# A change to a kernel

A Trainium2 kernel in raw Bass. Each change is traced through the code before it is run; then its result is given, and at the end why.

## The inputs

From the reference program:

~~~python
D_MODEL = 1024
BATCH = 1
SEQ = 256
DEPTH = 1
GDN_HEADS = 8
GDN_HEAD_DIM = 128
GDN_WIDTH = GDN_HEADS * GDN_HEAD_DIM
SSD_HEADS = 16
SSD_HEAD_DIM = 64
SSD_WIDTH = SSD_HEADS * SSD_HEAD_DIM
SSD_GROUPS = 2
SSD_STATE = 128
BC_WIDTH = SSD_GROUPS * SSD_STATE
MIX_WIDTH = GDN_WIDTH + SSD_WIDTH
CONV_K = 7
CHUNK = 64
N_EXPERTS = 16
EXPERT_FF = 512
EC_FACTOR = 2
EPS = 1e-6
DT_MIN = 1e-3
DT_MAX = 0.1
CONV_CH = 3 * GDN_WIDTH + SSD_WIDTH + 2 * BC_WIDTH
GATE_CH = GDN_WIDTH + SSD_WIDTH
SCALAR_CH = 4 * GDN_HEADS + 2 * SSD_HEADS
PROJ_OUT = CONV_CH + GATE_CH + SCALAR_CH
F32 = jnp.float32
DEPTH_2 = 2
BLOCK = 128
NEG = -1e30
MLA_HEADS = 8
MLA_Q_RANK = 256
MLA_KV_RANK = 128
MLA_NOPE = 64
MLA_ROPE = 32
MLA_V = 64
MLA_WIDTH = MLA_HEADS * MLA_V
ROPE_THETA = 10000.0
SWA_HEADS = 8
SWA_KV_HEADS = 2
SWA_GROUP = SWA_HEADS // SWA_KV_HEADS
SWA_HEAD_DIM = 64
SWA_WINDOW = 128
SWA_WIDTH = SWA_HEADS * SWA_HEAD_DIM
SWA_KV_WIDTH = SWA_KV_HEADS * SWA_HEAD_DIM
N_BRANCH = 3
def setup_inputs(seed=0):
    out = dict(first_inputs(seed))
    for name, value in second_inputs(seed + 1).items():
        if name != "x":
            out[name + "_2"] = value
    return out
def setup_inputs(seed=0):
    import zlib
    import numpy as np
    out = dict(_drawn_inputs(seed))
    spreads = {}
    factors = {'conv_b': 3.408,
     'gdn_norm_w': 4.728,
     'ssd_D': 5.606,
     'ssd_norm_w': 3.967,
     'norm2_w': 3.921,
     'b_ada_2': 2.773,
     'g_q_2': 8.0,
     'g_kv_2': 3.103,
     'sink_2': 28.578,
     'lam_k1_2': 8.0,
     'lam_k2_2': 19.842,
     'lam_q2_2': 2.817,
     'g_sub_2': 3.165}
    for name, (base, spread) in spreads.items():
        noise = np.random.default_rng([zlib.crc32(name.encode()), seed]).standard_normal(out[name].shape)
        drawn = base * np.exp(spread * noise) if base else spread * noise
        out[name] = __import__('jax').numpy.asarray(drawn.astype(out[name].dtype))
    for name, factor in factors.items():
        out[name] = (out[name] * factor).astype(out[name].dtype)
    return out
~~~

## The kernel

This version passes the check below. Parts that the changes do not touch are left out, as marked.

~~~python
import math
from contextlib import ExitStack
import concourse.bass as bass
from concourse import mybir
import numpy as np
P = 128
F32 = mybir.dt.float32
F32R = mybir.dt.float32r
ALU = mybir.AluOpType
ACT = mybir.ActivationFunctionType
AX_X = mybir.AxisListType.X
EPS = 1e-6
T = 256
TT = T // P
D = 1024
DK = D // P
GH, GD = 8, 128
# ... lines 18 to 20 left out
CONV_CH = 3 * GH * GD + SH * SP_ + 2 * SG * P
CT = CONV_CH // P
GATE_CH = GH * GD + SH * SP_
# ... lines 24 to 30 left out
NE, CAP, FF = 16, 32, 512
EG = P // CAP
# ... lines 33 to 35 left out
HS, KVS, DS = 8, 2, 64
HD, DD = 4, 64
# ... lines 38 to 43 left out
BIAS_W = 3 * P
QT0, KT0, VT0, XT0, BT0, CT0 = 0, 8, 16, 24, 32, 34
PROJ = CONV_CH + GATE_CH + SCAL
BLK = 4096
RING = 5
COLW = 512
# ... lines 50 to 53 left out
V_GPRE = 3 * P + CT
V_GQ = V_GPRE + L2 * DK
V_GKV = V_GQ + L2 * 2
V_BADA = V_CB + CT
# ... lines 58 to 62 left out
        self.sem, self.names, self.n = sem, names.split(), 0
    def at(self, name, r=0):
        return r * len(self.names) + self.names.index(name) + 1
    def one(self, name):
        due = self.names[self.n % len(self.names)]
        assert due == name, (due, name)
        self.n += 1
        return 1
# ... lines 71 to 93 left out
def constants_attention():
# ... lines 95 to 104 left out
    far[:HS, :RELS] = np.where(np.abs(rel) <= WINDOW, 0, NEG)
# ... lines 106 to 108 left out
def stream_plan():
    plan = [("w_in", 0, 0, DK, n * COLW, COLW) for n in range((CONV_CH + GATE_CH) // COLW)]
    for l in range(L2):
        plan += [("w_ada_2", l, 0, DK, n * COLW, COLW) for n in range(3 * D // COLW)]
    for k in range(0, MT, DK):
        plan += [("w_out", 0, k, DK, half * COLW, COLW) for half in range(2)]
    for g in range(NE // EG):
        for e in range(g * EG, (g + 1) * EG, 2):
            plan += [(w, (e, e + 1), k, DK // 2, 0, FF) for w in ("w_gate", "w_up") for k in (0, DK // 2)]
        for e in range(g * EG, (g + 1) * EG, 2):
            plan += [("w_down", (e, e + 1), k, FF // P // 2, 0, D) for k in (0, FF // P // 2)]
    for l in range(L2):
        for b in range(3):
            section = [("w_in_2", l, 0, DK, c0, n) for c0, n in SECTIONS[b]]
            plan += section if b == 0 else section[1:]
            gate = [("w_in_2", l, 0, DK, GATES0 + b * D + c * COLW, COLW) for c in range(2)]
            latent = [("w_uq_2", l, 0, RQ // P, 0, HM * QK_M), ("w_ukv_2", l, 0, RKV // P, 0, HM * (NOPE + VM))]
            plan += gate[0:1] + latent + gate[1:] if b == 0 else gate
            if b < 2:
                plan.append(("w_in_2", l, 0, DK, *SECTIONS[b + 1][0]))
            plan.append((("w_o_mla_2", "w_o_swa_2", "w_o_diff_2")[b], l, 0, BRANCH // P, 0, D))
        plan += [("w_out_2", l, 0, DK, half * COLW, COLW) for half in range(2)]
    return plan
SPLIT = ("w_in_2", "w_o_mla_2", "w_o_swa_2", "w_o_diff_2", "w_out_2")
SECTIONS = [[(0, 512), (512, 416)], [(928, 512), (1440, 256), (1696, 512)],
            [(2208, 512), (2720, 512), (3232, 512), (3744, 512)]]
GATES0 = 4256
def hybrid_kernel(nc, A, out, scratch):
    plan = stream_plan()
# ... lines 138 to 144 stand in the diff
            return ctx.enter_context(nc.semaphore(name))
        def sb(name, *dims, where=None):
            return (where or ctx).enter_context(nc.sbuf_tensor(name, [P, *dims], F32))
        def twin(name, *dims, where=None):
# ... lines 149 to 151 left out
        bank = [ctx.enter_context(nc.psum_tensor(f"bank{i}", [P, 512], F32)) for i in range(8)]
        ring, ring_r = zip(*[twin(f"ring{i}", BLK) for i in range(RING - 1)])
        with ExitStack() as first:
            ring += (sb(f"ring{RING - 1}", BLK, where=first),)
# ... lines 156 to 159 left out
        xres = sb("xres", TT, D)
        xT, xT_r = twin("xT", DK, T)
        cols = sb("cols", 4 * P)
        eye = sb("eye", P)
        small = sb("small", 64)
# ... lines 165 to 168 left out
        w_r = sb("w_r", DK, NE)
        slots = sb("slots", CAP)
        n2_rows = sb("n2_rows", DK)
        with ExitStack() as st:
            tri = sb("tri", 6 + 2 * len(LEVELS) + 1, P, where=st)
            nmask_r, eye_r = (st.enter_context(nc.sbuf_tensor(n, [P, k, P], F32R)) for n, k in (("nmask_r", 4), ("eye_r", 1)))
            brow = sb("brow", NSC, where=st)
            arow = sb("arow", NSC, where=st)
            drow = sb("drow", SH, where=st)
            cT = sb("cT", CT, T, where=st)
            xnat = sb("xnat", TT, SH * SP_, where=st)
            bnat = sb("bnat", TT, SG * P, where=st)
            sz = sb("sz", TT, NSB, where=st)
            sa = sb("sa", TT, NSB, where=st)
            sl = sb("sl", TT, NSB, where=st)
            dt = sb("dt", TT, NSB, where=st)
            g = sb("g", TT, NSC, where=st)
# ... lines 186 to 188 left out
            ed = sb("ed", TT, NSC, where=st)
            beta = sb("beta", TT, 2 * GH, where=st)
            nbias = sb("nbias", TT, 2 * GH, where=st)
            bed = sb("bed", TT, 2 * GH, where=st)
            dted = sb("dted", TT, NSC, where=st)
            ntmp = sb("ntmp", 2, 512, where=st)
            late_all = sb("late", 4, 512, where=st)
            late = [late_all[:, i, :] for i in range(4)]
            with ExitStack() as s2:
                rows = sb("rows", 4, P, where=s2)
                wscal = sb("wscal", DK, SCAL, where=s2)
                acc = sb("acc", 4, T, where=s2)
                raw = sb("raw", 4, T + CONV_K - 1, where=s2)
            with ExitStack() as s2:
# ... lines 203 to 206 left out
            free = cT[:, VT0:BT0, :].rearrange("p a n -> p (a n)")
# ... lines 208 to 211 left out
            LT = ring[2][:].rearrange("p (h i n) -> p h i n", h=GH, i=4)
            qkd = ring[3][:].rearrange("p (h i n) -> p h i n", h=GH, i=4)
            nsq = [ring[3][:, i * 512:(i + 1) * 512] for i in range(8)]
            work4 = ring[RING - 1][:]
# ... lines 216 to 223 left out
            df = [t.rearrange("p (d j) n -> p d j n", d=2) for t in (tiles(8, 8), ring[2][:, 0:1024].rearrange("p (i n) -> p i n", i=8))]
            tm = [t.rearrange("p (d j) n -> p d j n", d=2) for t in (tiles(16, 8), ring[2][:, 1024:2048].rearrange("p (i n) -> p i n", i=8))]
            xw = [cT[:, KT0 + 2 * i:KT0 + 2 * i + 2, :].rearrange("p a n -> p (a n)") for i in range(4)]
            hst = [free[:, (24 + 4 * i) * P:(28 + 4 * i) * P] for i in range(2)]
            yint = late
            onat = knat
            ynat = vnat
            mixT = cT[:, 0:MT, :]
        post = ctx.enter_context(ExitStack())
# ... lines 233 to 238 stand in the diff
        with ExitStack() as st:
            xn2, xn2_r = twin("xn2", TT, D, where=st)
            with ExitStack() as s2:
                xn2_hi = s2.enter_context(nc.sbuf_tensor("xn2_hi", [P, TT, D], F32R))
            hid = sb("hid", 2, FF, where=st)
            hidT = sb("hidT", 2, FF, where=st)
            f_norm = sb("f_norm", D, where=st)
            aff = sb("aff", TT, NE, where=st)
# ... lines 247 to 251 left out
            posn = sb("posn", TT, NE, where=st)
            sel = w_hi_r[0][:, 0:TT * NE * CAP].rearrange("p (t n) -> p t n", t=TT)
            selw = w_hi[0][:, TT * NE * CAP:2 * TT * NE * CAP].rearrange("p (t n) -> p t n", t=TT)
            rel_c = w_hi[1][:, 0:P + 4 * T]
            table = w_hi[1][:, P + 4 * T:P + 6 * T]
# ... lines 257 to 263 stand in the diff
            stat = sb("stat", 16, where=st)
            assert nc.sbuf_bytes_remaining > 0
        with ExitStack() as st:
            y = sb("y", TT, D, where=st)
            xn3 = y
# ... lines 269 to 278 left out
            smx = sb("smx", TT, HS, where=st)
            ssum = sb("ssum", TT, HS, where=st)
            rr = sb("rr", TT, HS, where=st)
# ... lines 282 to 285 left out
            gs = sb("gs", TT, D, where=st)
# ... lines 287 to 292 left out
            with ExitStack() as s2:
# ... lines 294 to 296 left out
                qcT, kcT = qkT[:, 0:HD], qkT[:, HD:2 * HD]
                vc = qkT[:, 2 * HD:3 * HD].rearrange("p a n -> p (a n)").rearrange("p (t n) -> p t n", t=TT)
            assert nc.sbuf_bytes_remaining > 0
        TRI = dict(ones=tri[:, 1, :], fw=tri[:, 2, :], bw=tri[:, 3, :])
        gmask = {b: tri[:, 6 + 2 * i:8 + 2 * i, :] for i, b in enumerate(LEVELS)}
        own = tri[:, 6 + 2 * len(LEVELS), :]
        blocks, inverses = (nc.dram_tensor(n, (P, SQ * SQ), F32, kind="Internal").ap() for n in ("blocks", "inverses"))
# ... lines 304 to 310 stand in the diff
            + [("conv_w", V_CW + i * P, i * V_CW_TILE * CT, min(V_CW_TILE, CONV_K - i * V_CW_TILE) * CT) for i in range(3)] \
            + [("b_ada_2", V_BADA, 0, L2 * MODS), ("g_sub_2", V_GSUB, 0, L2), ("c_2", V_C, 0, DK)] \
            + [("g_pre_2", V_GPRE, 0, L2 * DK), ("g_q_2", V_GQ, 0, L2 * 2), ("g_kv_2", V_GKV, 0, L2)]
        N_ROWS = len(ROW_LOADS)
        ROWS_IN = [V_C + DK, V_CW_TILE * CT, V_CW_TILE * CT, V_GKV + L2 - 3 * P]
        N_SMALL = 1 + 2 * 2 + 1
        def parts(block):
            name, i, k0, nk, c0, n = block
            if isinstance(i, tuple):
                return [A[name][0, e].rearrange("(p k) n -> p (k n)", p=P)[:, k0 * n:(k0 + nk) * n] for e in i]
            return [A[name][i].rearrange("(k p) n -> p k n", p=P)[:, k0:k0 + nk, c0:c0 + n]]
        def arrived(n):
            return 16 * sum(len(parts(plan[m])) for m in range(n + 1) if slot[m] == slot[n])
        def block_free(n):
            if plan[n][0] in SPLIT:
                return hi_read, max(h for h, part in enumerate(parts_of) if part[0] == n) + 1
            return used, sum(block[0] not in SPLIT for block in plan[:n + 1])
# ... lines 328 to 330 left out
        for h, (n, i, m) in enumerate(parts_of):
            name, l, _, _, c0, w = plan[n]
# ... lines 333 to 341 left out
        def part_views(h):
            n, i, m = parts_of[h]
            nk, w = plan[n][3], plan[n][5]
            return [v[slot[n]][:, 0:nk * w].rearrange("p (k n) -> p k n", k=nk)[:, :, i * w // m:(i + 1) * w // m]
                    for v in (ring, ring_r)] + [homes[hi_home[h][0]][:, 0:nk * w // m].rearrange("p (k n) -> p k n", k=nk)]
# ... lines 347 to 350 left out
        front_act = Steps(sem("front_act"), "rms n0 n1 n2 n3 n4 n5 n6 n7 beta eg ed")
# ... lines 352 to 354 left out
        conv_pe = Steps(sem("conv_pe"), "pair")
# ... lines 356 to 362 left out
        norm_sq = Steps(sem("norm_sq"), "pair")
        norm_pe = Steps(sem("norm_pe"), "pair")
        norm_act = Steps(sem("norm_act"), "pair")
        norm_dve = Steps(sem("norm_dve"), "pair")
# ... lines 367 to 400 left out
        mixT_pe = Steps(sem("mixT_pe"), "bank")
# ... lines 402 to 406 left out
        pre_pe = Steps(sem("pre_pe"), "table b0 b1 b2 b3 b4 b5 b6 b7 b8 b9 b10 b11 g0 g1 g2 g3")
        pre_act = Steps(sem("pre_act"), "lam b0 b1 b2 b3 b4 b5 b6 b7 b8 b9 b10 b11")
        pre_dve = Steps(sem("pre_dve"), "table lam mod g0 g1 g2 g3")
        table_out, table_in = sem("table_out"), sem("table_in")
        rt_act = Steps(sem("rt_act"), "rms n0 n1 n2 n3 exp affT")
# ... lines 412 to 416 left out
        sw_dve = Steps(sem("sw_dve"), "bank")
        ex_pe = Steps(sem("ex_pe"), "gate up hT y0 y1")
        ex_act = Steps(sem("ex_act"), "silu hT y1")
        ex_dve = Steps(sem("ex_dve"), "h y0")
# ... lines 421 to 423 left out
        ln_act = Steps(sem("ln_act"), "n0 n1 n2 n3")
# ... lines 425 to 427 left out
        xs_dve, os_dve = Steps(sem("xs_dve"), "x0 x1 x2 x3 y0 y1 y2 y3"), Steps(sem("os_dve"), "bank")
# ... lines 429 to 484 left out
        def _(sp):
            sp.dma_start(xres[:], A["x"][0].rearrange("(t p) d -> p t d", p=P)).then_inc(load_x, 16)
# ... lines 487 to 497 left out
            for n, (name, _, _, nk, _, w) in enumerate(plan):
                if slot[n] in slot[:n]:
                    sp.wait_ge(*block_free(max(m for m in range(n) if slot[m] == slot[n])))
                if n == n1:
                    sp.wait_ge(mix_ssd.sem, 1)
                for i, src in enumerate(parts(plan[n])):
# ... lines 504 to 506 left out
                    sp.dma_start(dst, src).then_inc(landed[slot[n]], 16)
# ... lines 508 to 521 left out
        def _(pe):
            taken = [0]
            def take(name):
# ... lines 525 to 529 left out
                pe.wait_ge(landed[slot[n]], arrived(n))
# ... lines 531 to 552 left out
            def mm(o, lhsT, rhs, start=True, stop=True):
                return release(nc.tensor.matmul(o, lhsT, rhs, start=start, stop=stop))
# ... lines 555 to 579 left out
            def conv_tiles(pair, w, j):
                b = pair % 4
                if pair >= 4:
                    pe.wait_ge(conv_in.sem, 2 * (pair - 4) + 2)
# ... lines 584 to 587 left out
                last.then_inc(conv_pe.sem, conv_pe.one("pair"))
# ... lines 589 to 623 left out
            def kq_decay(h):
                if h == 0:
                    pe.wait_ge(conv_in.sem, CT)
# ... lines 627 to 644 left out
            def nat_bank(i):
                dst, t0, t, q = NAT[i]
                b = i % 4
                if i == 0:
                    pe.wait_ge(conv_out.sem, CT)
# ... lines 650 to 696 left out
            for r in range(GH // 2):
# ... lines 698 to 750 left out
                    last.then_inc(p_.sem, p_.one("S"))
                for s in range(2):
                    h = 2 * r + s
                    p_, d_, a_ = gdn_pe[s], gdn_dve[s], gdn_act[s]
                    pe.wait_ge(a_.sem, a_.at("S", r))
# ... lines 756 to 758 left out
                    for i, (c, d) in enumerate(SECOND):
                        last = mm(q4(D_[s], i), cT[:, QT0 + h, c * P:(c + 1) * P], LT[:, h, 2 + i, :])
# ... lines 761 to 779 left out
            for gi in range(SG):
                for c in range(TT):
                    last = mm(q4(bank[0], 2 * gi + c), cT[:, BT0 + gi, c * P:(c + 1) * P], cT[:, CT0 + gi, c * P:(c + 1) * P])
# ... lines 783 to 806 left out
            for u in range(8):
# ... lines 808 to 815 left out
                else:
                    pe.wait_ge(ssds_act.sem, v + 1)
                    mm(bank[7][:], cT[:, CT0 + v // 2, (1 - sd) * P:(2 - sd) * P], hst[v % 2]
# ... lines 819 to 849 left out
            for b in range(4):
                if b == 0:
                    pe.wait_ge(rt_dve.sem, rt_dve.at("xn"))
                for j in range(4):
                    k, t = 2 * b + j // 2, j % 2
                    last = tr(q4(bank[b], j), xn2[:, t, k * P:(k + 1) * P])
# ... lines 856 to 858 left out
            for t in range(TT):
                for k in range(DK):
                    last = mm(bank[4][:, t * NE:(t + 1) * NE], xT[:, k, t * P:(t + 1) * P], w_r[:, k, :], k == 0, k == DK - 1)
            last.then_inc(rt_pe.sem, rt_pe.one("logits"))
            pe.wait_ge(rt_dve.sem, rt_dve.at("aff"))
            for t in range(TT):
                last = tr(bank[5][0:NE, t * P:(t + 1) * P], aff[:, t, :])
            last.then_inc(rt_pe.sem, rt_pe.one("affT"))
            pe.wait_ge(rt_dve.sem, rt_dve.at("mask"))
            for t in range(TT):
                last = tr(bank[4][:, t * NE:(t + 1) * NE], seqs[0:NE, t * P:(t + 1) * P])
            last.then_inc(rt_pe.sem, rt_pe.one("posn"))
            pe.wait_ge(load_att, 16 * N_ATT)
            mm(bank[5][0:HS + HD, :], relb[0:BUCKETS, :], rel_c[0:BUCKETS, P:P + 2 * T]).then_inc(pre_pe.sem, pre_pe.one("table"))
# ... lines 873 to 878 left out
                    last = mm(bank[k % 4][:], xn2_r[:, t, k::DK], sel[:, t, :], False, t == TT - 1)
                last.then_inc(gat_pe.sem, 1)
            def select_weights():
                for i in range(2):
                    for j in range(4):
# ... lines 884 to 898 stand in the diff
                for i in range(4):
                    l, half = i // 2, i % 2
                    if i == 1:
                        pe.wait_ge(pre_act.sem, pre_act.at("b10"))
# ... lines 903 to 907 left out
                    last.then_inc(pre_pe.sem, pre_pe.one(f"g{i}"))
            pe.wait_ge(gat_act.sem, DK)
            for gi in range(NE // EG):
                if gi:
                    pe.wait_ge(ex_dve.sem, ex_dve.at("h", gi - 1))
                for pair in range(2):
                    for o, name in ((0, "w_gate"), (1, "w_up")):
                        for k0 in range(0, DK, DK // 2):
                            w = take(name)
                            for k in range(DK // 2):
                                for i in range(2):
                                    j = 2 * pair + i
                                    e = gi * EG + j
# ... lines 921 to 932 stand in the diff
                    last = tr(q4(bank[2], j), hid[:, gi % 2, j::FF // P])
                last.then_inc(ex_pe.sem, ex_pe.one("hT"))
                pe.wait_ge(ex_act.sem, ex_act.at("hT", gi))
                if gi:
                    pe.wait_ge(ex_dve.sem, ex_dve.at("y0", gi - 1))
                    pe.wait_ge(ex_act.sem, ex_act.at("y1", gi - 1))
                for pair in range(2):
                    for k0 in range(0, FF // P, 2):
                        w = take("w_down")
                        for half in range(2):
                            for k in range(2):
                                for i in range(2):
                                    j = 2 * pair + i
                                    at = (k0 + k) * P + j * CAP
                                    last = mm(bank[4 + half][j * CAP:(j + 1) * CAP, :], hidT[:, gi % 2, at:at + CAP],
                                              w[:, 2 * i + k, half * 512:(half + 1) * 512], k0 + k == 0, k0 + k == FF // P - 1)
# ... lines 949 to 960 stand in the diff
            def at(pair, *index):
                return [v[index] for v in pair]
            every = slice(None)
            def job_bank(ahead=0):
# ... lines 965 to 1098 left out
                            last.then_inc(tq_pe.sem, tq_pe.one("bank"))
# ... lines 1100 to 1183 left out
                        last.then_inc(ot_pe.sem, ot_pe.one("bank"))
# ... lines 1185 to 1206 left out
                        last.then_inc(yt_pe.sem, yt_pe.one("bank"))
# ... lines 1208 to 1226 left out
        def _(act):
            n_chain = [0]
            def link(ins):
                n_chain[0] += 1
                ins.then_inc(act_chain, 1)
                act.wait_ge(act_chain, n_chain[0])
            def f(o, i, fn, scale=1.0, bias=0.0, **kw):
                return nc.scalar.activation(o, i, fn, scale=scale, bias=bias, **kw)
            def split_hi(h, most=99):
                for q in range(hi_done.n, min(2 * h + 2, 2 * len(parts_of), hi_done.n + most)):
                    n = parts_of[q // 2][0]
                    raw_, _, hi = piece(q)
                    if q % 2 == 0:
                        act.wait_ge(landed[slot[n]], arrived(n))
# ... lines 1241 to 1243 left out
                        elif home == "q0":
                            act.wait_ge(*block_free(max(m for m in range(n2) if slot[m] == RING - 1)))
                        if plan[n][0] == "w_out_2" and home == "q0":
                            act.wait_ge(un_V.sem, 8 * (3 * plan[n][1] + 3))
                        if home == "g":
                            act.wait_ge(bo_dve.sem, 12 * plan[n][1])
                    f(hi, raw_, ACT.Copy).then_inc(hi_done.sem, hi_done.one("piece"))
# ... lines 1251 to 1255 left out
            rms(small[:, 0:2], small[:, 2:4], D).then_inc(front_act.sem, front_act.one("rms"))
# ... lines 1257 to 1271 left out
            f(sl[:], sa[:], ACT.Ln, bias=1.0).then_inc(front_sl, 1)
            def conv_silu(n):
# ... lines 1274 to 1277 left out
                f(cT[:, n, :], acc[:, n % 4, :], ACT.Silu).then_inc(conv_out.sem, 1)
            def squares(i):
                act.wait_ge(conv_out.sem, 2 * i + 2)
                f(nsq[i], cT[:, 2 * i:2 * i + 2, :].rearrange("p a n -> p (a n)"), ACT.Square).then_inc(norm_sq.sem, 1)
# ... lines 1282 to 1290 left out
            for n in range(CT):
# ... lines 1292 to 1299 left out
                f(acc[:, i, :], raw[:, i, 0:T], ACT.Identity, scale=cols[:, V_CW + n:V_CW + n + 1],
                  bias=cols[:, V_CB + n:V_CB + n + 1]).then_inc(conv_tap0.sem, 1)
# ... lines 1302 to 1311 left out
            for n in range(CT - 3, CT):
# ... lines 1313 to 1317 left out
            def nat_copy(i):
# ... lines 1319 to 1324 left out
                f(o, v, ACT.Copy).then_inc(nat_out.sem, 1)
            act.wait_ge(front_dve.sem, front_dve.at("done"))
            for h in range(GH):
# ... lines 1328 to 1330 left out
                for c in range(TT):
                    for d in range(2):
                        i = 2 * c + d
                        last = f(E[h % 2][:, i, :], bank[2 + h % 2][:, i * P:(i + 1) * P], ACT.Exp,
                                 bias=nbias[:, c, d * GH + h:d * GH + h + 1])
# ... lines 1336 to 1344 left out
            for r in range(GH // 2):
# ... lines 1346 to 1348 left out
                def rows_out(n):
                    act.wait_ge(ada_pe.sem, ada_pe.at("rows", n))
                    f(ntmp[:, n % 2, :], bank[6][:], ACT.Copy).then_inc(ada_act.sem, ada_act.one("rows"))
                rows_out(3 * r)
                rows_out(3 * r + 1)
                for s, h, p_, d_, a_, o_ in each():
                    act.wait_ge(p_.sem, p_.at("X5", r))
                    f(X[s], bank[1 + 3 * s][:].rearrange("p (i n) -> p i n", i=4), ACT.Copy).then_inc(a_.sem, a_.one("X5"))
                rows_out(3 * r + 2)
                for s, h, p_, d_, a_, o_ in each():
                    act.wait_ge(p_.sem, p_.at("Y6", r))
                    f(Y[s], bank[2 + 3 * s][:].rearrange("p (i n) -> p i n", i=4), ACT.Copy).then_inc(a_.sem, a_.one("Y6"))
                for s, h, p_, d_, a_, o_ in each():
                    act.wait_ge(d_.sem, d_.at("us", r))
                    f(U[s][:, 0:2, :], bank[6 + s][:, 0:2 * P].rearrange("p (i n) -> p i n", i=2), ACT.Copy
                      ).then_inc(a_.sem, a_.one("u"))
                for s, h, p_, d_, a_, o_ in each():
                    act.wait_ge(p_.sem, p_.at("S", r))
                    f(LT[:, h, 2:4, :], bank[3 * s][:, 0:2 * P].rearrange("p (i n) -> p i n", i=2), ACT.Copy
                      ).then_inc(a_.sem, a_.one("S"))
                for s, h, p_, d_, a_, o_ in each():
                    act.wait_ge(p_.sem, p_.at("Q2", r))
                    for i, (c, d) in enumerate(((1, 0), (0, 1))):
                        last = f(QS[s][:, c, :], bank[6 + s][:, i * P:(i + 1) * P], ACT.Copy,
# ... lines 1373 to 1376 left out
            for t in range(TT):
                for h in range(GH):
                    last = f(cT[:, h, t * P:(t + 1) * P], onat[:, t, h * GD:(h + 1) * GD], ACT.Square,
                             accum_out=small[:, 8 + t * GH + h:9 + t * GH + h])
            link(last)
            r_ = small[:, 8:8 + TT * GH]
            link(f(r_, r_, ACT.Ln, scale=1.0 / GD, bias=EPS))
            f(r_, r_, ACT.Exp, scale=-0.5).then_inc(mix_act.sem, mix_act.one("gdn"))
            def mix_copy(i):
                act.wait_ge(mixT_pe.sem, i + 1)
                b = bank[i % 4 if i >= 4 else 0]
                if i < 4:
                    f(mixT[:, 2 * i:2 * i + 2, :], b[:].rearrange("p (a n) -> p a n", a=2), ACT.Copy,
                      scale=cols[:, V_GDN:V_GDN + 1]).then_inc(mixT_act.sem, 1)
                else:
                    for j in range(2):
                        v = V_SSD + 2 * (i - 4) + j
                        last = f(mixT[:, 2 * i + j, :], b[:, j * T:(j + 1) * T], ACT.Copy, scale=cols[:, v:v + 1])
                    last.then_inc(mixT_act.sem, 1)
            for u in range(8):
                act.wait_ge(ssd_min_pool.sem, u + 1)
                f(df[u % 2], df[u % 2], ACT.Exp).then_inc(ssd_act.sem, 1)
                if u % 2 == 0:
                    act.wait_ge(ssds_pe.sem, ssds_pe.at("h", u // 2))
                    f(hst[u // 2 % 2], bank[7][:], ACT.Copy).then_inc(ssds_act.sem, 1)
# ... lines 1402 to 1405 left out
            r_ = small[:, 24:24 + TT * SG]
# ... lines 1407 to 1410 left out
            for t in range(TT):
                link(f(xn2[:, t, :], xres[:, t, :], ACT.Square, accum_out=small[:, t:t + 1]))
            rms(small[:, 0:2], small[:, 2:4], D).then_inc(rt_act.sem, rt_act.one("rms"))
            for b in range(4):
                act.wait_ge(rt_pe.sem, rt_pe.at(f"x{b}"))
                for j in range(2):
                    k = 2 * b + j
                    last = f(xT[:, k, :], bank[b][:, j * T:(j + 1) * T], ACT.Copy, scale=cols[:, V_N2 + k:V_N2 + k + 1])
# ... lines 1419 to 1422 left out
            f(affT[0:NE, :], bank[5][0:NE, 0:T], ACT.Copy).then_inc(rt_act.sem, rt_act.one("affT"))
            for k in range(DK):
                act.wait_ge(gat_pe.sem, k + 1)
                f(xsT[:, k, :], bank[k % 4][:], ACT.Copy, scale=n2_rows[:, k:k + 1]).then_inc(gat_act.sem, 1)
            act.wait_ge(pre_dve.sem, pre_dve.at("lam"))
            f(lsum[:], lsum[:], ACT.Exp).then_inc(pre_act.sem, pre_act.one("lam"))
# ... lines 1429 to 1449 stand in the diff
                split_hi(read[0] + n)
                read[0] += n
            def do_job(job):
                act.wait_ge(pj_pe.sem, pj_act.n + 1)
# ... lines 1454 to 1457 left out
            def ln_squares(l, t):
# ... lines 1459 to 1462 left out
                link(f(xn3[:, t, :], xres[:, t, :], ACT.Square, accum_out=small[:, t:t + 1]))
                rms(small[:, t:t + 1], small[:, 2 + t:3 + t], D).then_inc(ln_rms.sem, ln_rms.one(f"t{t}"))
            def ln_copies(l, t):
                for i in range(2):
                    act.wait_ge(ln_pe.sem, ln_pe.at(f"x{2 * t + i}", l))
                    for j in range(4):
                        k = 4 * i + j
                        last = f(xT[:, k, t * P:(t + 1) * P], bank[2 * t + i][:, j * P:(j + 1) * P], ACT.Identity,
                                 scale=s_col[:, l, k:k + 1], bias=modc[:, l * MODS + k:l * MODS + k + 1])
                    last.then_inc(ln_act.sem, ln_act.one(f"n{2 * t + i}"))
            def latent_squares(t):
                act.wait_ge(pj_act.sem, pj_act.n)
                for i, (lo, n) in enumerate(((0, RQ), (RQ, RKV))):
                    last = f(tmp[:, 0, 0:n], cqkv[:, t, lo:lo + n], ACT.Square, accum_out=stat3[:, 2 * i + t:2 * i + t + 1])
# ... lines 1477 to 1482 left out
            for l in range(L2):
                for b in range(3):
# ... lines 1485 to 1507 left out
                    if b == 0:
                        act.wait_ge(mp_pe.sem, mp_pe.at("c0", l))
                        for i in range(2):
                            v = V_GQ + 2 * l + i
                            last = f(cqT[:, i, :], bank[0][:, i * T:(i + 1) * T], ACT.Copy, scale=cols[:, v:v + 1])
                        last.then_inc(mp_act.sem, mp_act.one("c0"))
                        act.wait_ge(mp_pe.sem, mp_pe.at("c1", l))
                        f(cqT[:, 2, :], bank[1][:, 0:T], ACT.Copy, scale=cols[:, V_GKV + l:V_GKV + l + 1]
                          ).then_inc(mp_act.sem, mp_act.one("c1"))
                        for dst, widths in ((qm, ((0, 512), (512, 256))), (kvm, ((0, 512), (512, 512)))):
                            for t in range(TT):
                                for lo, n in widths:
                                    do_job((0, 0, 0, 0, [(dst[:, t, lo:lo + n], 0, n, ACT.Copy, 1.0)]))
                        for i in range(8):
                            act.wait_ge(tq_pe.sem, 8 * l + i + 1)
                            dst = qmT if i < 4 else kmT
                            f(dst[0:QK_M, 2 * (i % 4):2 * (i % 4) + 2, :], bank[i % 2][0:QK_M, :].rearrange("p (a n) -> p a n", a=2),
                              ACT.Copy).then_inc(tq_act.sem, tq_act.one("bank"))
# ... lines 1526 to 1530 left out
                    def token_extras(t):
# ... lines 1532 to 1535 left out
                        elif b == 2:
                            act.wait_ge(to_dve.sem, to_dve.at("ss", r))
                            rms(rr[:, t, 0:HD], rr[:, t, 0:HD], 2 * DD).then_inc(to_act.sem, to_act.one("t"))
# ... lines 1539 to 1549 left out
                    for it in range(UNITS + 1):
                        if it < UNITS:
# ... lines 1552 to 1557 left out
                            for m in range(2):
                                src = bank[u % 2][:, m * T:(m + 1) * T] if b == 0 else prob[:, u % 2, m, :]
                                last = f(prob[:, u % 2, m, :], src, ACT.Exp, scale=SCALE_M if b == 0 else 1.0,
                                         bias=nmx[:, u % 2, m:m + 1], accum_out=ssum[:, t, 2 * i + m:2 * i + m + 1])
# ... lines 1562 to 1568 left out
                        if it >= 1:
# ... lines 1570 to 1574 left out
                            f(probT[:, u % 2, 0:w_], bank[2 + u % 2][:, 0:w_], ACT.Copy).then_inc(un_pT.sem, un_pT.one("unit"))
# ... lines 1576 to 1589 left out
                          scale=g_sub[:, l:l + 1] if b == 2 else 1.0).then_inc(ot_act.sem, ot_act.one("bank"))
# ... lines 1591 to 1600 left out
                      ).then_inc(yt_act.sem, yt_act.one("bank"))
# ... lines 1602 to 1621 left out
        def _(dve):
            n_chain = [0]
            def link(ins):
                n_chain[0] += 1
                ins.then_inc(dve_chain, 1)
                dve.wait_ge(dve_chain, n_chain[0])
# ... lines 1628 to 1854 left out
            sq = cT[:, KT0:KT0 + DK, :].rearrange("p (c a) n -> p c (a n)", c=TT)
# ... lines 1856 to 1859 left out
            r_ = small[:, 24:24 + TT * SG]
# ... lines 1861 to 1868 left out
            for half in range(2):
                dve.wait_ge(out_pe.sem, half + 1)
                for t in range(TT):
                    v = xres[:, t, half * COLW:(half + 1) * COLW]
# ... lines 1873 to 1875 left out
            inverse(small[:, 2:4])
            for t in range(TT):
                last = ts(xn2[:, t, :], xres[:, t, :], small[:, 2 + t:3 + t], None, ALU.mult)
# ... lines 1879 to 1881 left out
            link(nc.vector.tensor_copy(xn2_hi[:], xn2[:]))
            dve.wait_ge(rt_pe.sem, rt_pe.at("x3"))
            tt(xn2_r[:], xn2[:], xn2_hi[:].bitcast(F32), ALU.subtract)
            dve.wait_ge(rt_pe.sem, rt_pe.at("logits"))
            lg = bank[4][:, 0:TT * NE].rearrange("p (t e) -> p t e", t=TT)
            te = [P, TT, NE]
# ... lines 1888 to 1895 left out
            for i in range(CAP // 8):
                dst = work if i % 2 == 0 else affT
                link(nc.vector.max(best[0:NE, :], src[0:NE, :]))
                link(nc.vector.match_replace(dst[0:NE, :], best[0:NE, :], src[0:NE, :], -1.0))
                src = dst
            link(ts(work[0:NE, :], src[0:NE, :], 0.0, None, ALU.is_lt))
            link(nc.vector.tensor_tensor_scan(seqs[0:NE, :], ones_t[0:NE, :], work[0:NE, :], 0.0, ALU.mult, ALU.add))
            tt(seqs[0:NE, :], seqs[0:NE, :], work[0:NE, :], ALU.mult).then_inc(rt_dve.sem, rt_dve.one("mask"))
# ... lines 1904 to 1907 left out
            tec = [P, NE, CAP]
            for t in range(TT):
                sv = sel[:, t, :].rearrange("p (e c) -> p e c", e=NE)
                link(tt(sv, posn[:, t, :].unsqueeze(2).to_broadcast(tec), slots[:].unsqueeze(1).to_broadcast(tec), ALU.is_equal))
                last = tt(selw[:, t, :].rearrange("p (e c) -> p e c", e=NE), sv.bitcast(F32), aff[:, t, :].unsqueeze(2).to_broadcast(tec),
                          ALU.mult)
            last.then_inc(rt_dve.sem, rt_dve.one("sel"))
            dve.wait_ge(pre_pe.sem, pre_pe.at("table"))
            n = HS + HD
            tt(table[0:n, :], bank[5][0:n, :], rel_c[0:n, P + 2 * T:P + 4 * T], ALU.add
# ... lines 1918 to 1922 left out
            dve.wait_ge(pre_act.sem, pre_act.at("lam"))
# ... lines 1924 to 1930 left out
            for i in range(2):
                dve.wait_ge(sw_pe.sem, i + 1)
                nc.vector.tensor_copy(selwT[:, 2 * i:2 * i + 2, :], bank[6 + i][:].rearrange("p (a n) -> p a n", a=2)
                                      ).then_inc(sw_dve.sem, 1)
            for gi in range(NE // EG):
                dve.wait_ge(ex_pe.sem, ex_pe.at("up", gi))
# ... lines 1937 to 1950 stand in the diff
                v = xres[:, t, half * 512:(half + 1) * 512]
                last = tt(v, v, bank[i][:], ALU.add)
                if half:
                    last.then_inc(cmb_dve.sem, cmb_dve.one(f"h{t}"))
            split_lo(0)
            dve.wait_ge(cmb_act.sem, 1)
            inverse(small[:, 2:4])
            dve.wait_ge(load_moe, 16 * N_MOE)
            dve.wait_ge(cmb_dve.sem, cmb_dve.at("h1"))
            for t in range(TT):
                stt(out=xres[:, t, :], in0=xres[:, t, :], scalar=small[:, 2 + t:3 + t], in1=f_norm[:], op0=ALU.mult,
# ... lines 1962 to 1976 left out
            def normed_tokens(l, t):
                dve.wait_ge(ln_rms.sem, ln_rms.at(f"t{t}", l))
                inverse(small[:, 2 + t:3 + t])
                ts(xn3[:, t, :], xres[:, t, :], small[:, 2 + t:3 + t], None, ALU.mult).then_inc(ln_dve.sem, ln_dve.one(f"xn{t}"))
            def split_tokens(l, t):
                for i in range(2):
                    dve.wait_ge(ln_act.sem, ln_act.at(f"n{2 * t + i}", l))
                    k, n = slice(4 * i, 4 * i + 4), slice(t * P, (t + 1) * P)
                    split(xT[:, k, n], xT_hi[:, k, n], xT_r[:, k, n], xs_dve, f"x{2 * t + i}")
# ... lines 1986 to 1992 left out
            for l in range(L2):
                for b in range(3):
# ... lines 1995 to 2020 left out
                    def maxima(u):
# ... lines 2022 to 2027 left out
                        if b:
# ... lines 2029 to 2031 left out
                            bv = bias[:, 2 * i:2 * i + 2, w0:w0 + T] if b == 1 else \
                                bias[:, HS + i:HS + i + 1, w0:w0 + T].to_broadcast([P, 2, T])
# ... lines 2034 to 2055 left out
                    def token_out(t):
# ... lines 2057 to 2063 left out
                        if b == 2:
                            link(nc.vector.tensor_copy(o, bank[4 + t][:]))
                            link(tt(tmp[:, 0, :], o, o, ALU.mult))
                            nc.vector.tensor_reduce(rr[:, t, 0:HD], tmp[:, 0, :].rearrange("p (h n) -> p h n", h=HD), AX_X, ALU.add
                                                    ).then_inc(to_dve.sem, to_dve.one("ss"))
                            dve.wait_ge(to_act.sem, to_act_at[n_b] + t + 1)
                            ov = o.rearrange("p (h n) -> p h n", h=HD)
                            inverse(rr[:, t, 0:HD])
                            link(tt(ov, ov, rr[:, t, 0:HD].unsqueeze(2).to_broadcast([P, HD, P]), ALU.mult))
# ... lines 2073 to 2148 left out
        def _(pool):
            n_chain = [0]
            def link(ins):
                n_chain[0] += 1
                ins.then_inc(pool_chain, 1)
                pool.wait_ge(pool_chain, n_chain[0])
# ... lines 2155 to 2232 left out
            pool.dma_start(scratch[0:HS + HD, :], table[0:HS + HD, :]).then_inc(table_out, 16)
            pool.wait_ge(table_out, 16)
            pool.dma_start(strips[:], bass.AP(tensor=scratch.tensor, offset=0, ap=[[1, P], [2 * T, HS + HD], [1, BIAS_W]])
                           ).then_inc(table_in, 16)
# ... lines 2237 to 2268 left out
~~~

## The check

Each version is built for the chip and then run in the instruction-level simulator with its race detector on. The run must end, and the outputs must be finite and agree with the reference within bounds. A version can fail by a data race, a semaphore race, a deadlock, NaN or inf, wrong values, a read of memory that it has not written, or a refusal by the build. The simulator fills memory that was never written with NaN and refuses most reads of bytes that still belong to an earlier tile.

## Change 1, to the kernel above

~~~diff
--- before.py
+++ after.py
@@ -138,7 +138,7 @@
     parts_of = [(n, i, -(-k * w // HI)) for n, (name, _, _, k, _, w) in enumerate(plan) if name in SPLIT
                 for i in range(-(-k * w // HI))]
     n1, n2 = (next(n for n, block in enumerate(plan) if block[0] == name) for name in ("w_gate", "w_in_2"))
-    slot = [n % 2 if n < n1 else (n - n1 + 2) % RING if n < n2 else (n - n2) % (RING - 1) for n in range(len(plan))]
+    slot = [n % 2 if n < n1 else RING if n == n1 else (n - n1 + 1) % RING if n < n2 else (n - n2) % (RING - 1) for n in range(len(plan))]
     ctx = ExitStack()
     with ctx:
         def sem(name):
@@ -233,6 +233,7 @@
         rot = sb("rot", TT, ROPE, where=post)
         g_post = sb("g_post", L2, D, where=post)
         bias = sb("bias", HS + HD, BIAS_W, where=post)
+        ring += (bias[:].rearrange("p h n -> p (h n)"),)
         s_col = sb("s_col", L2, DK, where=post)
         sink = sb("sink", L2, HS, where=post)
         nlam = sb("nlam", L2, where=post)
@@ -257,7 +258,7 @@
             xsT = sb("xsT", DK, NE * CAP, where=st)
             selwT = sb("selwT", NE // EG, T, where=st)
             strips = sb("strips", HS + HD, BIAS_W, where=st)
-            ysb = strips[:].rearrange("p h n -> p (h n)")[:, 0:NE // EG * D].rearrange("p (g n) -> p g n", g=NE // EG)
+            ysb = [xn2[:, t, :] for t in range(TT)] + [xT[:, t * DK // 2:(t + 1) * DK // 2, :].rearrange("p k n -> p (k n)") for t in range(TT)]
             relb = sb("relb", HS + HD, where=st)
             lam = sb("lam", 4, L2, DD, where=st)
             lsum = sb("lsum", 2, L2, where=st)
@@ -304,7 +305,7 @@
         def block_rows(v, d, q):
             return bass.AP(tensor=v.tensor, offset=(d * 64 + q * 16) * SQ * SQ, ap=[[SQ, SQ], [SQ * SQ, GH * TT], [1, SQ]])
         load_x, load_eye, load_tri, load_rows, load_small = map(sem, ("load_x", "load_eye", "load_tri", "load_rows", "load_small"))
-        landed = [sem(f"landed{i}") for i in range(RING)]
+        landed = [sem(f"landed{i}") for i in range(RING + 1)]
         used = sem("used")
         ROW_LOADS = [("norm1_w", V_N1, 0, DK), ("norm2_w", V_N2, 0, DK), ("ssd_norm_w", V_SSD, 0, DK),
                      ("gdn_norm_w", V_GDN, 0, 1), ("conv_b", V_CB, 0, CT)] \
@@ -884,15 +885,15 @@
                         gi, t = 2 * i + j // 2, j % 2
                         last = tr(q4(bank[6 + i], j), selw[:, t, gi * P:(gi + 1) * P])
                     last.then_inc(sw_pe.sem, 1)
-            def bias_strips():
-                pe.wait_ge(table_in, 16)
-                for h in range(HS + HD):
-                    if h == 1:
-                        pe.wait_ge(sw_dve.sem, 1)
-                    if h >= 2:
-                        pe.wait_ge(pre_act.sem, pre_act.at(f"b{h - 2}"))
-                    mm(bank[3 + 3 * (h % 2)][:, 0:BIAS_W], rel_c[:, 0:P], strips[:, h, :]
-                       ).then_inc(pre_pe.sem, pre_pe.one(f"b{h}"))
+            def bias_strip(h):
+                if h == 0:
+                    pe.wait_ge(table_in, 16)
+                if h == 1:
+                    pe.wait_ge(sw_dve.sem, 1)
+                if h >= 2:
+                    pe.wait_ge(pre_act.sem, pre_act.at(f"b{h - 2}"))
+                nc.tensor.matmul(bank[3 + 3 * (h % 2)][:, 0:BIAS_W], rel_c[:, 0:P], strips[:, h, :], start=True, stop=True
+                                 ).then_inc(pre_pe.sem, pre_pe.one(f"b{h}"))
             def modulation_gates():
                 pe.wait_ge(pre_dve.sem, pre_dve.at("mod"))
                 pe.wait_ge(sw_dve.sem, 2)
@@ -921,12 +922,13 @@
                                     last = mm(bank[o][j * CAP:(j + 1) * CAP, :], xsT[:, k0 + k, e * CAP:(e + 1) * CAP],
                                               w[:, i * (DK // 2) + k, :], k0 + k == 0, k0 + k == DK - 1)
                             block_read()
+                            if gi == 1:
+                                bias_strip(4 * pair + 2 * o + k0 // (DK // 2))
                         if pair:
                             last.then_inc(ex_pe.sem, ex_pe.one(("gate", "up")[o]))
                     if gi == 0 and pair == 0:
                         select_weights()
-                        bias_strips()
-                if gi == 0:
+                if gi == 2:
                     modulation_gates()
                 pe.wait_ge(ex_dve.sem, ex_dve.at("h", gi))
                 for j in range(4):
@@ -949,12 +951,14 @@
                             if pair and k0:
                                 last.then_inc(ex_pe.sem, ex_pe.one(f"y{half}"))
                         block_read()
+                        if gi == 1:
+                            bias_strip(8 + 2 * pair + k0 // 2)
             pe.wait_ge(ex_dve.sem, ex_dve.at("y0", 3))
             pe.wait_ge(ex_act.sem, ex_act.at("y1", 3))
             for i in range(4):
                 t, half = i // 2, i % 2
                 for gi in range(NE // EG):
-                    last = mm(bank[i][:], selwT[:, gi, t * P:(t + 1) * P], ysb[:, gi, half * 512:(half + 1) * 512],
+                    last = mm(bank[i][:], selwT[:, gi, t * P:(t + 1) * P], ysb[gi][:, half * 512:(half + 1) * 512],
                               gi == 0, gi == NE // EG - 1)
                 last.then_inc(cmb_pe.sem, 1)
             xs, os_ = [xT_hi[:], xT_r[:]], [oT_hi[:], oT_r[:]]
@@ -1429,21 +1433,28 @@
             def bias_out(h):
                 act.wait_ge(pre_pe.sem, pre_pe.at(f"b{h}"))
                 f(bias[:, h, :], bank[3 + 3 * (h % 2)][:, 0:BIAS_W], ACT.Copy).then_inc(pre_act.sem, pre_act.one(f"b{h}"))
-            for h in range(HS + HD):
-                bias_out(h)
             for gi in range(NE // EG):
+                if gi == 1:
+                    for h in range(6):
+                        bias_out(h)
                 act.wait_ge(ex_pe.sem, ex_pe.at("gate", gi))
                 if gi >= 2:
                     act.wait_ge(ex_pe.sem, ex_pe.at("hT", gi - 2))
                 f(hid[:, gi % 2, :], bank[0][:], ACT.Silu).then_inc(ex_act.sem, ex_act.one("silu"))
+                if gi == 1:
+                    for h in (6, 7):
+                        bias_out(h)
                 act.wait_ge(ex_pe.sem, ex_pe.at("hT", gi))
                 f(hidT[:, gi % 2, :], bank[2][:], ACT.Copy).then_inc(ex_act.sem, ex_act.one("hT"))
+                if gi == 1:
+                    for h in range(8, HS + HD):
+                        bias_out(h)
                 act.wait_ge(ex_pe.sem, ex_pe.at("y1", gi))
-                f(ysb[:, gi, 512:1024], bank[5][:], ACT.Copy).then_inc(ex_act.sem, ex_act.one("y1"))
+                f(ysb[gi][:, 512:1024], bank[5][:], ACT.Copy).then_inc(ex_act.sem, ex_act.one("y1"))
             split_hi(1)
             for t in range(TT):
                 act.wait_ge(cmb_dve.sem, cmb_dve.at(f"h{t}"))
-                link(f(xn2[:, t, :], xres[:, t, :], ACT.Square, accum_out=small[:, t:t + 1]))
+                link(f(hid[:].rearrange("p a n -> p (a n)"), xres[:, t, :], ACT.Square, accum_out=small[:, t:t + 1]))
             rms(small[:, 0:2], small[:, 2:4], D).then_inc(cmb_act.sem, cmb_act.one("rms"))
             read = [0]
             def hi_before(n):
@@ -1937,14 +1948,14 @@
                 dve.wait_ge(ex_act.sem, ex_act.at("silu", gi))
                 v = hid[:, gi % 2, :]
                 tt(v, v, bank[1][:], ALU.mult).then_inc(ex_dve.sem, ex_dve.one("h"))
-                if gi == 0:
+                if gi == 2:
                     for i in range(4):
                         l, half = i // 2, i % 2
                         dve.wait_ge(pre_pe.sem, pre_pe.at(f"g{i}"))
                         v = g_post[:, l, half * 512:(half + 1) * 512]
                         tt(v, v, bank[7 if i % 2 == 0 else 3][:], ALU.mult).then_inc(pre_dve.sem, pre_dve.one(f"g{i}"))
                 dve.wait_ge(ex_pe.sem, ex_pe.at("y0", gi))
-                nc.vector.tensor_copy(ysb[:, gi, 0:512], bank[4][:]).then_inc(ex_dve.sem, ex_dve.one("y0"))
+                nc.vector.tensor_copy(ysb[gi][:, 0:512], bank[4][:]).then_inc(ex_dve.sem, ex_dve.one("y0"))
             for i in range(4):
                 t, half = i // 2, i % 2
                 dve.wait_ge(cmb_pe.sem, i + 1)
~~~

### Trace

1. The hunks, in order.
   - `slot`: block n1 (first `w_gate`) takes slot RING = 5; block n1+1 takes 2, n1+2 takes 3, n1+3 takes 4, n1+4 takes 0.
   - `ring += (bias...)`: slot 5 is the memory of `bias`.
   - `ysb` becomes two halves of `xn2` and two of `xT`, no longer `strips`.
   - `landed` grows to RING + 1 semaphores.
   - `bias_strips` becomes `bias_strip(h)`, on banks 3 and 6, `pre_pe` and `pre_act`.
   - The strips move into gi == 1, between the expert matmuls. `modulation_gates` moves to gi == 2.
   - The combine matmuls read `ysb[gi]`.
   - ACT spreads `bias_out` over gi == 1, and the square's discarded output goes to `hid`.
   - DVE moves the gate products to gi == 2 and writes `ysb[gi]`.

2. Slot sizes. `bias` holds (8 + 4) * 384 = 4608 floats, 18432 bytes a partition. A block is BLK = 4096 floats, so it fits. n1 is a `w_gate` pair, outside SPLIT, so `ring_r` (4 entries) is never indexed at 5 by `part_views`. `landed[5]` exists, and `arrived(n1)` counts two parts, 32. The view has two dimensions like the other ring entries. Size and indexing close.

3. Who guards the DMA into slot 5? On the SP queue, `if slot[n] in slot[:n]` is false for n1, because slot 5 appears once. The only wait attached to n1 is `sp.wait_ge(mix_ssd.sem, 1)`. Previously n1 went to ring[2], which carries `LT` and, of the SSD part, `df[1]` and `tm[1]`. Question: is every earlier user of the bytes under `bias` finished at that point?

4. Those bytes. `post` is entered after the first-layer stack `st` has closed, so it starts at the base where `tri` started.
   - In `post`: `rot` is 2 * 32 floats = 256 bytes and `g_post` is 2 * 1024 floats = 8192 bytes, so `bias` spans base + 8448 to base + 26880. The 16384-byte block n1 spans 8448 to 24832.
   - In `st`: `tri` is (7 + 2 * len(LEVELS)) * 512 bytes, `nmask_r` 2048, `eye_r` 512, then `brow`, `arow` and `drow` of a few hundred bytes in all, then `cT`.
   - The value of LEVELS is in a part left out. With three levels, `cT` starts near 9.5 KiB; with one or four levels it moves by only 1 KiB a level.
   - CT = (3 * 1024 + 1024 + 512) / 128 = 36, so `cT` is 36 * 1024 = 36864 bytes.

   `mixT = cT[:, 0:MT, :]` is its first 16 tiles, 16384 bytes, about 9.5 to 25.9 KB. Tiles 8 to 15 start 8192 bytes into it, near 17.7 KB, and lie largely inside the target of n1. The overlap survives any plausible LEVELS.

5. When is `mixT` last read? The plan puts four `w_out` blocks directly before n1: `for k in range(0, MT, DK)` by two halves, so n1-4, n1-3 (tiles 0 to 7) and n1-2, n1-1 (tiles 8 to 15). These multiply `mixT` into the banks of `out_pe`, and DVE then adds them to `xres`. The expert gather follows much later.

6. How far can SP run ahead? Block n1-1 reuses the slot of n1-3, so SP waits until n1-3 is used, then starts n1-1, then reaches n1. Nothing makes SP wait for n1-2 or n1-1 to be used. At that point block n1-1 has just been issued, and the PE must still wait on `landed` before it reads tiles 8 to 15 of `mixT` against it. So DMA n1 writes `bias` while the PE still has to read `mixT` from the same bytes.

7. Could `mix_ssd` itself cover this? Its increment is in a part left out. Its use for slot 2 only requires the temporaries there to be dead, and by its name it ends the SSD mix, before the transposes into tiles 8 to 15 of `mixT` counted by `mixT_pe`. A wait covering the out projection could use `out_pe`, and no wait on it appears on SP. The Trainium skill's DMA page says that a wait happens on the issuing sequencer. No printed wait orders these two, so the suspicion stands.

8. Later reuse of slot 5. `bias_out(0)` writes `bias` after `pre_pe` b0, which is issued in gi == 1, after the gi == 0 matmuls on n1. The skill's tensor page says matmuls complete in program order, so that access is ordered.

9. Does the new interleaving deadlock? On the PE in gi == 1, strips 0 to 3 go in pair 0 and 4 to 7 in pair 1. Strip 2 waits for b0 and strip 7 for b5. ACT performs outputs 0 to 5 after y1 of gi 0 and before its wait for gate of gi 1. Strip 5 is issued with the last gate block of pair 1, before the gate increment, so ACT can finish output 5. Strips 6 and 7 need outputs 4 and 5 only. Outputs 6 and 7 follow the silu; strips 8 and 9 need exactly those, and outputs 8 to 11 follow the hT copy. The order of names in `pre_pe` and `pre_act` is kept. No cycle.

10. Gates at gi == 2. ACT has passed b11 by then, so `pre_act` b10 is met. DVE does h of gi 2 first, then the gate products, and the PE waits for h only after `modulation_gates`. No cycle, and banks 3 and 7 are outside the expert banks 0, 1, 2, 4 and 5.

11. `ysb`. `xn2` is last read by the gather through `xn2_r`, and the PE waits `gat_act` DK before the experts, so y1 and y0 of gi 0 come after. An `xT` half is 4 * 256 = 1024 floats, the right shape. `xT` was read by the logits, long before. The square into `hid` is 1024 floats, after `cmb_dve`, when the last hT transposes have finished. These close.

12. Weighing. One fault is found: the prefetch of the first `w_gate` block into `bias` shares bytes with `mixT`, which the last two `w_out` blocks still read, with no semaphore between. It precedes everything in the expert section. Wrong values would also follow where the load lands early, but the race detector should report the unordered pair first. The left-out meaning of `mix_ssd` is the main doubt. The version is expected to fail with a data race.

Verdict before the run: it fails with a data race (chance of passing: 13 in 100).

### Result

The version failed with a data race.

~~~text
RaceCondition: Single-core race (core 0)
WRITE(bias) without proper synchronization with prior op WRITE(cT) which is Activation instruction #300, but this WRITE is only synchronized with Activation instructions through #299. The current op is SDMA packets on HWDGE queue of SP (qSPDynamicHW) engines 0,1,2,3,4,5,6,7,8,9,10,11,12,13,14,15 (#56 on engine 0).
Prior Instruction I-7485 : ACT Activation wait:S[mixT_pe]>=5 out=[dt.float32@cT_set+2048:[[9216, 128], [1, 256]]] in=[dt.float32@bank0_set:[[512, 128], [1, 256]], 0, dt.float32@cols_set+16:[[512, 128], [1, 1]], 0] func=ActivationFunctionType.Copy 
Current Instruction I-136 :  SP DMACopy out=[dt.float32@bias_set+2048:[[4608, 128], [1, 2048]]] in=[dt.float32@in_w_gate_dram_set+524288:[[4096, 128], [1, 2048]]] queue=qSPDynamicHW mode=Copy oob_is_err=True cce_op=AluOpType.bypass single_packet=False ant_dge_precooked=True  update:S[landed5]+=16
~~~

## Trying a fix

Steps 4 to 7 found this fault: I-136, updating `landed5`, writes `bias` over `cT`, while I-7485, ACT #300 after `mixT_pe` >= 5, is unordered because the wait reaches only #299. SP must wait for `out_pe` 2, which also covers the `w_out` reads of `mixT`.

~~~diff
--- before.py
+++ after.py
@@ -502,4 +502,5 @@
                 if n == n1:
                     sp.wait_ge(mix_ssd.sem, 1)
+                    sp.wait_ge(out_pe.sem, 2)
                 for i, src in enumerate(parts(plan[n])):
                     dst = ring[slot[n]][:, i * nk * w:(i + 1) * nk * w]
~~~

DVE reads the finished output banks at `out_pe` counts 1 and 2, so count 2 should follow every `mixT` read, and through the PE's waits every `mixT` copy. All `w_out` loads are issued before SP waits, so no cycle is seen. The left-out increments of `out_pe` are the small doubt; a hidden race in `ysb`, the strips or the moved gates is the larger one. Chance of passing: 82 in 100.

The patched version passed the check.

The run confirms that waiting for `out_pe` 2 suffices for the check; the patched version was not run on a chip. It is a cure: the load now follows the last `w_out` reads. That relies on left-out `out_pe` increments, as the forecast said. It gives up prefetching block n1, and later SP loads, during the out projection. The moved strips and `ysb` passed only together. Waiting on `block_free(n1 - 1)` is likely another mend.

## Why change 1 failed

The deciding rule, from the message and the Trainium skill's DMA page, is that a DMA is ordered after another engine's work only through what its issuing sequencer has waited for. Earlier, n1 used ring[2], whose last users `mix_ssd` covers; neither that wait nor the wait for block n1-3 reaches the copies into tiles 8 to 15 of `mixT`, or the reads by the last two `w_out` blocks. A chip could lose `mixT` or the weights (not run).

The trace in hindsight. The forecast of a data race was right, and steps 4 to 7 decided it. The detector named the ACT write of tile 8, earlier than the PE reads of the same tiles that step 6 followed.

Step 9 is false in "before the gate increment": `last.then_inc` is attached to the expert matmul emitted before `bias_strip(5)`, so strip 5 comes after it. The no-cycle conclusion survives, since ACT serves outputs 0 to 5 before waiting for that gate.

Step 10 is too strong in "ACT has passed b11 by then": strip 11 waits only for b9, and no printed wait holds the PE until b11 before `modulation_gates`. The wait for `pre_act` b10 inside it orders the reuse of bank 3, and it can be met because ACT needs only strips already issued.

Step 7 guessed the meaning of `mix_ssd` and step 4 the value of LEVELS; the result settles both as far as this overlap needs. The patched version passed, so no second fault was hidden behind the first in this check.

To carry over. When a prefetch is sent to a tile of a later allocation scope, add up which earlier tiles share its bytes, and check that the waits on the issuing queue cover their last writes and reads, not just those of the buffer used before.
